# A change to a kernel

A Trainium2 kernel in raw Bass. Each change is traced through the code before it is run; then its result is given, and at the end why.

## The inputs

From the reference program:

~~~python
D_MODEL = 1024
BATCH = 1
SEQ = 256
DEPTH = 2
HEAD_DIM = 64
N_MIXERS = 2
DSW_GROUPS = ((128, 1), (512, 4), (2048, 16))
DSW_N_GROUPS = len(DSW_GROUPS)
DSW_HEADS_PER_GROUP = D_MODEL // (2 * HEAD_DIM)
DSW_HEADS = DSW_N_GROUPS * DSW_HEADS_PER_GROUP
DSW_OUT_WIDTH = DSW_HEADS_PER_GROUP * HEAD_DIM
MOBA_HEADS = D_MODEL // HEAD_DIM
MOBA_BLOCK = 256
MOBA_TOPK = 3
MOBA_Q_CHUNK = 32
D_FF = 4 * D_MODEL
REL_BUCKETS = 32
REL_MAX_DISTANCE = 2048
BIAS_HEADS = max(DSW_HEADS, MOBA_HEADS)
N_A_LAYERS = (DEPTH + 1) // 2
N_B_LAYERS = DEPTH // 2
EPS = 1e-6
NEG = -1e30
SCALE = HEAD_DIM ** -0.5
CTX_LEN = 256
GRID_W = 64
ROPE_THETA = 10000.0
QBLK = 128
A_HEADS = (D_MODEL // 2) // HEAD_DIM
A_KV_HEADS = A_HEADS // 4
A_WIDTH = A_HEADS * HEAD_DIM
B_WIDTH = D_MODEL - A_WIDTH
CONV_WIDTH = 31
AB_IN = A_WIDTH + 2 * A_KV_HEADS * HEAD_DIM + 2 * B_WIDTH
C_HEADS = (D_MODEL // 2) // HEAD_DIM
C_KV_HEADS = C_HEADS // 4
C_WIDTH = C_HEADS * HEAD_DIM
WINDOW = 128
def setup_inputs(seed=0):
    out = dict(first_inputs(seed))
    for name, value in second_inputs(seed + 1).items():
        if name != "x":
            out[name + "_2"] = value
    return out
def setup_inputs(seed=0):
    import zlib
    import numpy as np
    out = dict(_drawn_inputs(seed))
    spreads = {}
    factors = {'norm_mix': 4.647,
     'norm_ffn': 3.232,
     'a_q_gain': 8.0,
     'a_k_gain': 8.0,
     'b_q_gain': 8.0,
     'b_k_gain': 8.0,
     'ctx_2': 3.723,
     'mod_b_2': 2.802,
     'ln1_g_2': 8.0,
     'ln2_g_2': 5.759,
     'q_norm_a_2': 8.0,
     'k_norm_a_2': 8.0,
     'conv_b_2': 8.0,
     'conv_ln_g_2': 8.0,
     'conv_ln_b_2': 8.0,
     'q_norm_c_2': 8.0,
     'k_norm_c_2': 22.826,
     'sink_c_2': 8.0,
     'pool_scale_2': 8.0,
     'rt_grp_b_2': 8.0,
     'rt_exp_b_2': 8.0}
    for name, (base, spread) in spreads.items():
        noise = np.random.default_rng([zlib.crc32(name.encode()), seed]).standard_normal(out[name].shape)
        drawn = base * np.exp(spread * noise) if base else spread * noise
        out[name] = jnp.asarray(drawn.astype(out[name].dtype))
    for name, factor in factors.items():
        out[name] = (out[name] * factor).astype(out[name].dtype)
    return out
~~~

## The kernel

This version passes the check below. Parts that the changes do not touch are left out, as marked.

~~~python
from contextlib import ExitStack
import numpy as np
import concourse.bass as bass
from concourse import mybir
def Record(**fields):
    return type("Record", (), fields)
F32, I32, U32 = mybir.dt.float32, mybir.dt.int32, mybir.dt.uint32
ALU, ACT, AX = mybir.AluOpType, mybir.ActivationFunctionType, mybir.AxisListType.X
P = 128
D = 1024
KD = D // P
SEQ = CTX = 256
HD = 64
SCALE = HD ** -0.5
EPS = 1e-6
NEG = -1e30
BANK = 512
# ... lines 18 to 20 left out
A_HEADS, B_HEADS = NG * GH, 16
BUCKETS, MAX_DIST = 32, 2048
TOEP = 384
D_FF = 4 * D
FF_TILES = D_FF // BANK
MOD_N = 6 * D // BANK
TAPS = 31
# ... lines 28 to 34 left out
MOD_STEPS = 2 * KD - 1
# ... lines 36 to 57 left out
    parts["slot"] = np.tile(np.arange(CAP), (P, 1))
# ... lines 59 to 61 left out
    parts["first"] = np.tile(EG - np.arange(EG), (P, 1))
    parts["full"] = np.tile(CAP * np.arange(1, FULL + 1), (P, 1))
# ... lines 64 to 69 left out
    col = 0
# ... lines 71 to 74 left out
    table = np.concatenate([np.asarray(a, np.float32).reshape(P, -1) for a in parts.values()], 1)
# ... lines 76 to 83 left out
    diag = np.zeros((BUCKETS, 3 * TOEP), np.float32)
# ... lines 85 to 113 left out
VROWS = _row
N_VLOADS = len(VEC) + 8
N_VACT = 8
# ... lines 117 to 120 left out
        self.used, self.next = [0] * RING, 0
    def tiles(self, n, trips=1):
# ... lines 123 to 133 left out
    def __init__(self, eng, sem, start=0):
        self.eng, self.sem, self.n = eng, sem, start
# ... lines 136 to 138 left out
    def wait(self):
        self.eng.wait_ge(self.sem, self.n)
def build(nc, ins, out):
    ctx = ExitStack()
    with ctx:
# ... lines 144 to 146 left out
        def sem(name):
            return ctx.enter_context(nc.semaphore(name))
# ... lines 149 to 151 left out
        def shared(kind, **totals):
            if kind not in kinds:
                kinds[kind] = (sems(kind, " ".join(totals)), {n: 0 for n in totals})
            sem_set, base = kinds[kind]
            before = Record(**base)
            for n, total in totals.items():
                base[n] += total
            return sem_set, before
# ... lines 160 to 162 left out
        hx = sb("hx", [P, 2, D])
        xn = sb("xn", [P, 2, D])
# ... lines 165 to 169 left out
        convw = sb("convw", [P, 4, TAPS])
# ... lines 171 to 173 left out
        small = sb("small", [P, 144])
# ... lines 175 to 177 left out
        PS = ctx.enter_context(nc.psum_tensor("PS", [P, 8, BANK], F32))
        def C(name):
            a, b = CONST[name]
            return const[:, a:b]
        ident = C("ident")
# ... lines 183 to 192 left out
        XL = area(0, KD, SEQ)
        def vcol(name, i=0, n=1):
            return vec[:, VEC[name] + i:VEC[name] + i + n]
        def w8(tile, n=BANK):
            return ring[:, tile.slot, 0:KD * n].rearrange("p (k n) -> p k n", k=KD)
# ... lines 198 to 204 left out
        R = Ring()
        T_aqkv = R.tiles(9)
        T_awo = R.tiles(1)
        T_ffn = [None, None]
# ... lines 209 to 229 left out
        full = [sem(f"tile_full{s}") for s in range(RING)]
        used = [sem(f"tile_used{s}") for s in range(RING)]
        def use(tile, i=0):
            return i * tile.per + tile.first
        def tile_full(eng, tile, i=0):
# ... lines 235 to 253 stand in the diff
            for s, v in events:
                eng.wait_ge(s, v)
        def pe_norm(pe, n):
            for t in range(2):
                pe.wait_ge(n.s.norm, n.b.norm + t + 1)
                for k in range(KD):
                    col = (k % 2) * SEQ + t * P
# ... lines 261 to 271 stand in the diff
            for s, v in n.ready:
                act.wait_ge(s, v)
# ... lines 274 to 280 left out
        def act_norm(act, n, table_ready=()):
            act_norm_sums(act, n)
            at(act, *table_ready)
            norm_out(act, n, 0)
# ... lines 285 to 293 left out
        def dve_norm(dve, n, between=None):
            dve_norm_rows(dve, n)
            if between:
                between()
            norm_out(dve, n, 1)
        def norm_out(eng, n, half):
            for k in range(4 * half, 4 * half + 4):
                if k % 2 == 0:
                    eng.wait_ge(n.s.turned, n.b.turned + k // 2 + 1)
                src, dst = PS[:, n.bank + k // 2, (k % 2) * SEQ:(k % 2 + 1) * SEQ], n.dst[:, k, :]
# ... lines 304 to 323 stand in the diff
                unit.last = not hold and (u == len(units) - 1 or units[u + 1].tile is not unit.tile)
                if unit.last:
                    unit.done = (used[unit.tile.slot], unit.tile.first + 1)
                else:
                    products += 1
                    unit.done = (s.product, b.product + products)
                unit.free = []
                if unit.qk:
                    unit.n, n_qk = n_qk, n_qk + 1
                    unit.free.append((s.norm, b.norm + n_qk))
                if unit.v is not None:
                    n_v += 1
                    unit.free.append((s.value, b.value + n_v))
            q.qks = [u for u in units if u.qk]
            q.done = [(s.out, b.out + n_qk), (s.value, b.value + n_v)]
            return q
        def unit(tile, t, width=BANK, qk=None, v=None, v_src=0):
# ... lines 341 to 357 stand in the diff
            if between:
                between()
            if waiting:
                pe_turn_heads(pe, q, waiting)
        def pe_turn_heads(pe, q, w):
# ... lines 363 to 368 left out
            mm.then_inc(q.s.turned, 1)
        def act_qkv(act, q):
            waiting = []
            for u, w in enumerate(q.units):
# ... lines 373 to 379 stand in the diff
                        act.wait_ge(q.s.sum, q.b.sum + w.n - 1)
# ... lines 381 to 387 stand in the diff
                    waiting.append(w)
            if waiting:
                act_heads_out(act, q, waiting.pop())
        def act_heads_out(act, q, w):
            act.wait_ge(q.s.turned, q.b.turned + w.n + 1)
# ... lines 393 to 397 left out
        def stat(i, n):
            return small[:, 16 + (i * 2 + n % 2) * 8:24 + (i * 2 + n % 2) * 8]
        def dve_qkv(dve, q, between=None):
            own = own_steps(dve)
            for u, w in enumerate(q.units):
# ... lines 403 to 418 left out
                if w.qk.rope is None:
                    for c in range(w.qk.dup):
                        ins = dve.tensor_tensor(dst[:, :, c, :], src, inv, ALU.mult)
# ... lines 422 to 436 left out
                for c in range(w.qk.dup):
                    ins = dve.tensor_tensor(dst[:, :, c, :], r[1], r[2], ALU.add)
# ... lines 439 to 441 left out
        def paired_attention(steps, ready, probs, turned, turned_bank, score_bank, score_bufs, out_bank, biased=True,
                             sinks=None):
# ... lines 444 to 459 left out
        def pe_pairs(pe, a, between=None):
# ... lines 461 to 507 left out
        def act_pairs(act, a, between=None):
# ... lines 509 to 537 left out
        def dve_pairs(dve, a, between=None):
# ... lines 539 to 581 left out
        def proj_stage(src, units, ready, temp=None, bank=lambda u: u % 8):
# ... lines 583 to 594 left out
        def pe_proj(pe, x, first=0):
            at(pe, *x.ready)
            for u, w in enumerate(x.units):
                if u < first:
                    continue
                tile_full(pe, w.tile)
                if u >= 8:
                    pe.wait_ge(x.s.added, x.b.added + u - 7)
                for i, (k, rhs) in enumerate(w.terms):
                    mm = pe.matmul(PS[:, x.bank(u), :], x.src(k)[:, w.t * P:(w.t + 1) * P], rhs,
                                   start=(i == 0), stop=(i == len(w.terms) - 1))
                mm.then_inc(w.done[0], 1)
        def pe_proj_part(pe, x, u, first, last):
            w = x.units[u]
            tile_full(pe, w.tile)
            for i in range(first, last):
                k, rhs = w.terms[i]
                mm = pe.matmul(PS[:, x.bank(u), :], x.src(k)[:, w.t * P:(w.t + 1) * P], rhs,
                               start=(i == 0), stop=(i == len(w.terms) - 1))
            if last == len(w.terms):
                mm.then_inc(w.done[0], 1)
        def dve_proj(dve, x, units=None):
            for u, w in enumerate(x.units):
                if units is not None and u not in units:
                    continue
                gated = x.temp[:, u % 2, :]
                at(dve, w.done)
                src = PS[:, x.bank(u), :]
                if w.gate is not None:
                    dve.tensor_tensor(gated, src, w.gate, ALU.mult).then_inc(x.s.gated, 1)
# ... lines 625 to 641 stand in the diff
                    if not isinstance(j, int) or j:
                        pe.wait_ge(s.relu, b0.relu + 2 * j - 1 + b)
                    for c in (2 * b, 2 * b + 1):
                        for k in range(KD):
# ... lines 646 to 652 stand in the diff
                for t in range(2):
                    for h in range(2):
                        for c in range(4):
# ... lines 656 to 661 stand in the diff
                for tile in tiles:
                    tile_used(pe, tile, i)
                for g in range(4):
                    mm = pe.matmul(PS[32 * g:32 * g + 32, 2 + half, :], ones[:, 0:32], macc[half][:, g, :],
# ... lines 666 to 673 stand in the diff
            for j in range(1, FF_TILES - 3):
# ... lines 675 to 696 left out
        def act_ffn(act, f, tail=None):
            s, b0 = f.s, f.b
            for j in range(FF_TILES):
                if tail and j == FF_TILES - 1:
                    act.wait_ge(s.mod_sum, b0.mod_sum + MOD_N // 2)
                    tail()
                tile, i = ffn_tile(f.t, j)
                for b in range(2):
# ... lines 705 to 715 stand in the diff
                    dve.wait_ge(s.relu, b0.relu + 2 * j + b + 1)
                    dve.tensor_tensor(hiddenT[:, j % 2, 2 * b:2 * b + 2, :].rearrange("p a b -> p (a b)"),
                                      relu[:, b, :], relu[:, b, :], ALU.mult).then_inc(s.hidden, 1)
            def mod_part(r, b, tile, i, ks):
                base = b0.mod_step + (2 * r + b) * MOD_STEPS
                for k in ks:
                    for v in range(2):
# ... lines 723 to 725 left out
                        else:
                            dve.wait_ge(s.mod_step, base + n - 1)
                            ins = dve.scalar_tensor_tensor(acc, w, silu_c[:, k, v:v + 1], acc, ALU.mult, ALU.add)
# ... lines 729 to 749 left out
            if rows:
                rows()
# ... lines 752 to 762 stand in the diff
                if r:
                    pool.wait_ge(s.mod_row, b0.mod_row + r)
                for b in range(2):
                    cols = slice((2 * r + b) * BANK, (2 * r + b + 1) * BANK)
                    pool.dma_start(modbias[64 * b:64 * b + 64, :],
                                   ins["mod_b_2"][f.l:f.l + 1, cols].to_broadcast([64, BANK])).then_inc(s.mod_bias, 16)
                pool.wait_ge(s.mod_row, b0.mod_row + r + 1)
                for b in range(2):
                    cols = slice((2 * r + b) * BANK, (2 * r + b + 1) * BANK)
                    pool.dma_start(mod_d[f.l, :, cols], modrow[64 * b:64 * b + 64:32, :]).then_inc(s.mod_out, 16)
# ... lines 773 to 779 stand in the diff
            for t in range(2):
# ... lines 781 to 787 stand in the diff
                for t in range(2):
                    scores, values, keys = [], [[], []], P * (t + 1)
                    for g in range(groups):
                        c = g * GH // 2 + p
                        for u in range(2):
                            half = slice(u * HD, (u + 1) * HD)
                            scores.append((u, g * keys, qkT[half, c, t * P:(t + 1) * P], qkT[half, k_pair0 + c, 0:keys]))
                            values[u] += [v[:, kt, (2 * c + u) * HD:(2 * c + u + 1) * HD] for kt in range(t + 1)]
                    steps.append(Record(scores=scores, values=values, width=groups * keys,
                                         bias=[bias_of(p, u)[:, :, SEQ - keys:SEQ] for u in range(2)],
# ... lines 798 to 806 left out
        at_a = paired_attention(
            paired_steps(GH // 2, NG, 12, v_a, lambda p, u: bias_bufs_a[p % 3][:, u],
                         lambda p: [(s_bias[p % 3], 32 * (p // 3 + 1))], ot_a),
            q_a.done, lambda i, u: area(W0 + 1536 * (i % 2) + 768 * u, 768)[:, 0:NG * P * (i % 2 + 1)],
            [area(W0 + 3072, wide)], lambda j: 4, lambda i, u: 2 * u, 1, 7)
# ... lines 812 to 822 stand in the diff
            for t in range(2):
# ... lines 824 to 830 stand in the diff
                         lambda p, u: bias_bufs_b[p // 4][:, 2 * (p % 4) + u:2 * (p % 4) + u + 1],
# ... lines 832 to 835 left out
        pr_b = proj_stage(lambda k: ot_b[:, k, :], [
# ... lines 837 to 844 stand in the diff
                for k in range(KD):
# ... lines 846 to 1074 left out
        def dve_moe(dve, m, first=None, after=None):
# ... lines 1076 to 1095 left out
            do(dve.tensor_tensor(m.gmark, m.gmark, over(C("first"), shape, 1), ALU.mult))
# ... lines 1097 to 1119 left out
            dve.tensor_tensor(m.slot_hot, over(C("slot"), [P, n, CAP], 1), over(pos, [P, n, CAP], 2),
                              ALU.is_equal).then_inc(s.placed, 1)
# ... lines 1122 to 1131 left out
                row_done(dve.tensor_scalar(m.row[:, first:last], PS[:, 7, first:last], -2.0, C("half"),
                                           ALU.mult, ALU.add))
# ... lines 1134 to 1147 left out
                do(dve.tensor_tensor(marks, over(pos, [P, n, full], 2), over(C("full")[:, 0:full], [P, n, full], 1),
                                     ALU.is_ge))
# ... lines 1150 to 1159 left out
                dve.tensor_tensor(m.slot_hot, over(C("slot"), [P, n, CAP], 1), over(slot, [P, n, CAP], 2),
                                  ALU.is_equal).then_inc(s.placed, 1)
# ... lines 1162 to 1326 left out
        s_mod = sems("mod", "rows turned copied gain")
# ... lines 1328 to 1347 left out
        def grouped_steps(tiles, out, keys_of, bias_of=None):
# ... lines 1349 to 1375 left out
        s_conv = sems("conv", "w_rows w_turned w_ready taps diagonal product evicted part pooled mean centred squared var root inverse scaled out")
# ... lines 1377 to 1382 left out
        L.at = second_attention(grouped_steps(4, ot_ab, lambda t: (0, 512) if t < 2 else (SEQ, SEQ + CTX)),
                                L.qc.done + L.q.done + glu_done, 6, biased=False)
# ... lines 1385 to 1389 left out
        L.pr = proj_stage(lambda k: ot_ab[:, k, :] if k < 4 else MT[:, k, :], out_units(T_abo, (2, 3), (0, 1)),
                          L.at.done, temp=area(12288, 2, BANK))
# ... lines 1392 to 1399 left out
        units = attention_units(T_cd[0], T_cd[1], (0, 1), (0, 1, 2, 3), "q_norm_c_2", "k_norm_c_2")
# ... lines 1401 to 1411 left out
        L.at = second_attention(
            grouped_steps(2, MT1, lambda t: (0, 512), lambda t: band[:, t:t + 1, :]),
            L.q.done + [(s_band.loaded, 16), (s_nsinks, 1)], 7,
            sinks=lambda p, u, sign: sinks[:, (1 - sign) // 2, 2 * p:2 * p + 2][:, u if isinstance(u, slice) else slice(u, u + 1)])
        L.pr = proj_stage(lambda k: MT1[:, k, :], out_units(T_cdo, (0, 1)), L.at.done + [(s_pool.out, 4)])
# ... lines 1417 to 1494 left out
        convrows = modacc[0:TAPS, 1, :]
        s_out = sem("out_stored")
        vrows = arena[0:VROWS, 11264:11264 + P]
        table = arena[0:BUCKETS, 11400:11400 + A_HEADS]
        diag = arena[0:BUCKETS, 16000:16000 + 3 * TOEP]
# ... lines 1500 to 1514 left out
        s_vrows_pool = sem("vec_rows_loaded_by_pool")
# ... lines 1516 to 1534 left out
        def _(sp):
            def load(tile, src, i=0):
                assert tile.first or isinstance(i, int)
                if tile.first:
                    sp.wait_ge(used[tile.slot], use(tile, i))
                kk, n = src.shape[1], src.shape[2]
                sp.dma_start(ring[:, tile.slot, 0:kk * n].rearrange("p (k n) -> p k n", k=kk), src)\
                    .then_inc(full[tile.slot], 16)
            def columns(w, n, width=BANK):
                c = slice(n, n + width) if isinstance(n, int) else bass.ds(n, width)
                return w[:, c].rearrange("(k p) n -> p k n", p=P)
            def ffn_loads(l, T):
# ... lines 1547 to 1560 left out
                load(T.tail[4], columns(w1, (FF_TILES - 1) * BANK))
                load(T.tail[5], rows(FF_TILES - 2))
# ... lines 1563 to 1569 stand in the diff
            load(T_awo[0], ins["a_w_o"][0].rearrange("(k p) n -> p k n", p=P))
            ffn_loads(0, T_ffn[0])
# ... lines 1572 to 1631 left out
            for n, t in enumerate(combine_order(2)):
                sp.wait_ge(moes[1].s.combined, moes[1].b.combined + n + 1)
                sp.dma_start(out[0][t * P:(t + 1) * P, :], hx[:, t, :]).then_inc(s_out, 16)
            sp.wait_ge(s_out, 32)
# ... lines 1636 to 1669 stand in the diff
                if slot >= 6 and slot % 4 == 2 and p < KD:
# ... lines 1671 to 1679 stand in the diff
            at(pe, *mod_ready, (s_conv.w_ready, 1))
# ... lines 1681 to 1775 left out
        def _(act):
            vector_loads(act, s_vfirst, slice(0, 1))
            vector_loads(act, s_vrows, slice(1, N_VACT))
            act.dma_start(diag, ins["shape_diag"]).then_inc(s_diag, 16)
            act.dma_start(table, ins["rel_bias"]).then_inc(s_diag, 16)
# ... lines 1781 to 1800 stand in the diff
            act_ffn(act, f_b, tail=ctx_sums)
# ... lines 1802 to 1885 left out
        def _(dve):
            dve.memset(silu_c[:, :, :], 0.0).then_inc(s_set, 1)
            dve.memset(ones, 1.0).then_inc(s_set, 1)
            def vectors():
# ... lines 1890 to 1896 stand in the diff
            for brow, rows, part in ((browA, A_HEADS, 1), (browB, B_HEADS, 2)):
                dve.scalar_tensor_tensor(brow, PS[0:rows, 7, 0:TOEP], 1 / SCALE,
                                         diag[0:rows, part * TOEP:(part + 1) * TOEP], ALU.mult, ALU.add)\
# ... lines 1900 to 1908 stand in the diff
                dve.wait_ge(s_mod.copied, l + 1)
                for j in range(2):
                    for which in range(2):
                        sc = l * 96 + j * 48 + 24 * which + 8
# ... lines 1913 to 1927 stand in the diff
                for v in range(2):
                    gain = rope_gain[:, v, :]
                    tab = rope_tab[:, v, 0, :].rearrange("p (t d) -> p t d", t=2)
                    dve.tensor_tensor(tab, rope_src[:, 0, :].rearrange("p (t d) -> p t d", t=2),
                                      gain.unsqueeze(1).to_broadcast([P, 2, HD]), ALU.mult).then_inc(L.s.rope_ready, 1)
# ... lines 1933 to 2025 left out
        def _(pool):
# ... lines 2027 to 2037 left out
            def bias_load_b(half):
# ... lines 2039 to 2045 stand in the diff
            bias_load_a(2)
            pool.wait_ge(at_a.s.top, at_a.b.top + 4)
            bias_load_a(3)
            bias_store(browB, bias_b)
            pool_ffn(pool, f_a)
# ... lines 2051 to 2061 stand in the diff
            L0, L1 = second
            def rope_loads(L, q_name, k_name):
# ... lines 2064 to 2100 left out
def kernel(**inputs):
# ... lines 2102 to 2104 left out
    table, diag, rope, window, band = shape_constants()
    arrays = {name: np.ascontiguousarray(a) for name, a in inputs.items()}
    arrays.update(shape_table=table, shape_diag=diag, shape_rope=rope, shape_window=window, shape_pool=band)
    ins = {name: nc.dram_tensor(name, a.shape, mybir.dt.from_np(a.dtype), kind="ExternalInput").ap()
# ... lines 2109 to 2112 left out
~~~

## The check

Each version is built for the chip and then run in the instruction-level simulator with its race detector on. The run must end, and the outputs must be finite and agree with the reference within bounds. A version can fail by a data race, a semaphore race, a deadlock, NaN or inf, wrong values, a read of memory that it has not written, or a refusal by the build. The simulator fills memory that was never written with NaN and refuses most reads of bytes that still belong to an earlier tile.

## Change 1, to the kernel above

~~~diff
--- before.py
+++ after.py
@@ -235,19 +235,29 @@
             eng.wait_ge(full[tile.slot], (use(tile, i) + 1) * 16)
         def tile_used(eng, tile, i=0):
             eng.wait_ge(used[tile.slot], use(tile, i) + 1)
-        s_const, s_x = sem("const_loaded"), sem("x_loaded")
+        s_const, s_x, s_half = sem("const_loaded"), sem("x_loaded"), sem("first_weight_half_loaded")
         s_set = sem("silu_zeroed_ones_set")
         s_own = sem("vector_own_step")
         s_vrows, s_vT, s_vec, s_silu = sem("vec_rows_loaded"), sem("vec_transposed"), sem("vec_ready"), sem("silu_ready")
         s_diag, s_brow, s_bsb, s_bd = sem("diag_loaded"), sem("bias_rows"), sem("bias_rows_ready"), sem("bias_stored")
         def norm_stage(src, dst, gain, shift, ready, bank=0, col=0, spare=None):
-            s, b = shared("norm", squares=2, root=2, norm=2, turned=4, out=8)
+            s, b = shared("norm", squares=2, root=2, norm=2, turned=4, out_act=4, out_dve=4)
             return Record(src=src, dst=dst, gain=gain, shift=shift, ready=ready, s=s, b=b, bank=bank,
                            squares=[xn[:, t] if spare is None else spare for t in range(2)],
                            total=small[:, col:col + 2], root=small[:, col + 4:col + 6],
                            inverse=small[:, col + 6:col + 8],
-                           turned=(s.turned, b.turned + 4), done=[(s.out, b.out + 8)],
+                           turned=(s.turned, b.turned + 4),
+                           done=[(s.out_act, b.out_act + 4), (s.out_dve, b.out_dve + 4)],
                            read=[(s.norm, b.norm + 2), (s.squares, b.squares + 2)])
+        def raw_norm_stage(src, gain, added, order, banks, col, inverse_col):
+            rooted = int(order is BY_TOKENS)
+            s, b = shared("norm", squares=2, root=rooted, norm=rooted, turned=4, out_act=2, out_dve=2)
+            return Record(src=src, gain=gain, added=added, order=order, banks=banks, s=s, b=b,
+                          total=small[:, col:col + 2], eps2=small[:, col + 2:col + 4], root=small[:, col + 4:col + 6],
+                          inverse=small[:, inverse_col:inverse_col + 2],
+                          first=[(s.out_dve, b.out_dve + 1), (s.out_act, b.out_act + 1)],
+                          done=[(s.out_dve, b.out_dve + 2), (s.out_act, b.out_act + 2)],
+                          squared=[(s.squares, b.squares + 2)])
         def own_steps(dve):
             return counts.setdefault("own", Count(dve, s_own))
         def at(eng, *events):
@@ -261,11 +271,52 @@
                     mm = pe.transpose(PS[:, n.bank + k // 2, col:col + P], xn[:, t, k * P:(k + 1) * P], ident)
                     if t == 1 and k % 2:
                         mm.then_inc(n.s.turned, 1)
+        def pe_raw_turn(pe, n, i):
+            t, h = n.order[i]
+            at(pe, *n.added(t, h))
+            for k in range(4):
+                mm = pe.transpose(PS[:, n.banks[i], k * P:(k + 1) * P],
+                                  n.src[:, t, (4 * h + k) * P:(4 * h + k + 1) * P], ident)
+            mm.then_inc(n.s.turned, 1)
+        def act_raw_out(act, n, i):
+            t, h = n.order[i]
+            act.wait_ge(n.s.turned, n.b.turned + i + 1)
+            for k in range(4):
+                out = act.activation(XL[:, 4 * h + k, t * P:(t + 1) * P], PS[:, n.banks[i], k * P:(k + 1) * P],
+                                     ACT.Copy, scale=n.gain[:, 4 * h + k:4 * h + k + 1])
+            out.then_inc(n.s.out_act, 1)
+        def dve_raw_out(dve, n, i):
+            t, h = n.order[i]
+            dve.wait_ge(n.s.turned, n.b.turned + i + 1)
+            dve.tensor_tensor(XL[:, 4 * h:4 * h + 4, t * P:(t + 1) * P],
+                              PS[:, n.banks[i], :].rearrange("p (k t) -> p k t", k=4),
+                              n.gain[:, 4 * h:4 * h + 4].unsqueeze(2).to_broadcast([P, 4, P]), ALU.mult)\
+               .then_inc(n.s.out_dve, 1)
+        def act_raw_square(act, n, t):
+            for h in range(2):
+                at(act, *n.added(t, h))
+            act.activation(xn[:, t], n.src[:, t], ACT.Square, accum_out=n.total[:, t:t + 1]).then_inc(n.s.squares, 1)
+        def act_raw_root(act, n):
+            act.wait_ge(n.s.squares, n.b.squares + 2)
+            root(act, n.root, n.total, D).then_inc(n.s.root, 1)
+        def dve_raw_scales(dve, n):
+            dve.wait_ge(n.s.root, n.b.root + 1)
+            own = own_steps(dve)
+            own(dve.tensor_scalar(n.eps2, n.total, EPS / D, EPS * EPS, ALU.mult, ALU.add))
+            dve.reciprocal(n.inverse, n.root).then_inc(n.s.norm, 1)
+            own.wait()
+        def dve_raw_square_inverse(dve, n):
+            dve.wait_ge(n.s.squares, n.b.squares + 2)
+            own = own_steps(dve)
+            own(dve.tensor_scalar(n.eps2, n.total, 1.0 / D, EPS, ALU.mult, ALU.add))
+            own.wait()
+            own(dve.reciprocal(n.inverse, n.eps2))
+            own.wait()
         def pe_awake(pe, bank, n):
             for _ in range(n):
                 pe.matmul(PS[:, bank, :], ones, const[:, 0:BANK], start=True, stop=True)
-        def root(act, dst, total, n):
-            return act.activation(dst, total, ACT.Sqrt, bias=C("eps"), scale=1.0 / n)
+        def root(act, dst, total, n, eps=None):
+            return act.activation(dst, total, ACT.Sqrt, bias=C("eps") if eps is None else eps, scale=1.0 / n)
         def act_root_table(act):
             act.activation(small[:, 15:16], C("eps"), ACT.Sqrt)
         def act_norm_sums(act, n, tiles=(0, 1)):
@@ -304,20 +355,20 @@
                 g, b = n.gain[:, k:k + 1], None if n.shift is None else n.shift[:, k:k + 1]
                 if half == 0:
                     if b is None:
-                        eng.activation(dst, src, ACT.Copy, scale=g).then_inc(n.s.out, 1)
+                        eng.activation(dst, src, ACT.Copy, scale=g).then_inc(n.s.out_act, 1)
                     else:
-                        eng.activation(dst, src, ACT.Identity, scale=g, bias=b).then_inc(n.s.out, 1)
+                        eng.activation(dst, src, ACT.Identity, scale=g, bias=b).then_inc(n.s.out_act, 1)
                 elif b is None:
-                    eng.tensor_scalar(dst, src, g, None, ALU.mult).then_inc(n.s.out, 1)
+                    eng.tensor_scalar(dst, src, g, None, ALU.mult).then_inc(n.s.out_dve, 1)
                 else:
-                    eng.tensor_scalar(dst, src, g, b, ALU.mult, ALU.add).then_inc(n.s.out, 1)
-        def qkv_stage(src, units, normed, squares, rotated=None, hold=False):
+                    eng.tensor_scalar(dst, src, g, b, ALU.mult, ALU.add).then_inc(n.s.out_dve, 1)
+        def qkv_stage(src, units, normed, squares, rotated=None, hold=False, raw=None, halves=None):
             n = sum(bool(w.qk) for w in units)
             released = 0 if hold else len({id(w.tile) for w in units})
             s, b = shared("heads", product=len(units) - released, square=n, sum=n,
                           root=n, norm=n, turned=n, out=n, value=sum(w.v is not None for w in units))
             q = Record(src=src, units=units, normed=normed, squares=squares, rotated=rotated,
-                        s=s, b=b)
+                        s=s, b=b, raw=raw, halves=halves)
             products = n_qk = n_v = 0
             for u, unit in enumerate(units):
                 unit.first = u == 0 or units[u - 1].tile is not unit.tile
@@ -341,17 +392,29 @@
             return Record(tile=tile, t=t, width=width, qk=qk, v=v, v_src=v_src)
         def heads(n, dst, gain=None, rope=None, dup=1):
             return Record(n=n, dst=dst, gain=gain, rope=rope, dup=dup, pairs=n * dup // 2)
-        def pe_qkv(pe, q, between=None):
+        def pe_qkv(pe, q, between=None, behind=None):
             waiting = None
             for u, w in enumerate(q.units):
-                if w.first:
+                split = u == 0 and q.halves is not None
+                if split:
+                    at(pe, q.halves)
+                elif w.first:
                     tile_full(pe, w.tile)
                 if u >= 4:
                     at(pe, *q.units[u - 4].free)
+                if q.raw is not None and u < 2:
+                    at(pe, *(q.raw.done if u else q.raw.first))
                 for k in range(KD):
+                    if k == KD // 2 and u == 0 and q.raw is not None:
+                        pe_raw_turn(pe, q.raw, 2)
+                        pe_raw_turn(pe, q.raw, 3)
+                        if split:
+                            tile_full(pe, w.tile)
                     mm = pe.matmul(PS[:, u % 4, 0:w.width], q.src[:, k, w.t * P:(w.t + 1) * P],
                                    w8(w.tile, w.width)[:, k, :], start=(k == 0), stop=(k == KD - 1))
                 mm.then_inc(w.done[0], 1)
+                if behind and u == 0:
+                    behind()
                 if waiting:
                     pe_turn_heads(pe, q, waiting)
                 waiting = w if w.qk else None
@@ -373,7 +436,11 @@
                 at(act, w.done)
                 if w.v is not None:
                     n = w.width - w.v_src
-                    act.copy(w.v, PS[:, u % 4, w.v_src:w.v_src + n]).then_inc(q.s.value, 1)
+                    src = PS[:, u % 4, w.v_src:w.v_src + n]
+                    if q.raw is None:
+                        act.copy(w.v, src).then_inc(q.s.value, 1)
+                    else:
+                        act.activation(w.v, src, ACT.Copy, scale=q.raw.inverse[:, w.t:w.t + 1]).then_inc(q.s.value, 1)
                 if w.qk:
                     n = w.qk.n * HD
                     if w.n >= 2:
@@ -381,7 +448,10 @@
                     act.activation(q.squares[:, w.n % 2, 0:n], PS[:, u % 4, 0:n], ACT.Square)\
                        .then_inc(q.s.square, 1)
                     act.wait_ge(q.s.sum, q.b.sum + w.n + 1)
-                    root(act, stat(2, w.n)[:, 0:w.qk.n], stat(0, w.n)[:, 0:w.qk.n], HD).then_inc(q.s.root, 1)
+                    if q.raw is not None and w.n == 0:
+                        act.wait_ge(q.raw.s.norm, q.raw.b.norm + 1)
+                    root(act, stat(2, w.n)[:, 0:w.qk.n], stat(0, w.n)[:, 0:w.qk.n], HD,
+                         None if q.raw is None else q.raw.eps2[:, w.t:w.t + 1]).then_inc(q.s.root, 1)
                 if waiting:
                     act_heads_out(act, q, waiting.pop())
                 if w.qk:
@@ -625,17 +695,34 @@
                     dve.wait_ge(x.s.gated, x.b.gated + u + 1)
                     src = gated
                 dve.tensor_tensor(w.res, w.res, src, ALU.add).then_inc(x.s.added, 1)
-        def ffn_stage(l, tiles, ready):
+        def ffn_stage(l, tiles, raw):
             two, pairs = 2 * FF_TILES, MOD_N // 2
-            s, b = shared("mlp", w1=FF_TILES, relu=two, hidden=two, added=4, mod_step=2 * pairs * MOD_STEPS,
+            s, b = shared("mlp", product=FF_TILES + 3, relu=two, hidden=two, added=4, mod_step=2 * pairs * MOD_STEPS,
                           mod_sum=pairs, mod_row=pairs, mod_bias=32 * pairs, mod_out=32 * pairs)
-            return Record(l=l, t=tiles, ready=ready, s=s, b=b, done=[(s.added, b.added + 4)],
+            return Record(l=l, t=tiles, raw=raw, s=s, b=b, done=[(s.added, b.added + 4)],
                            mod_stored=[(s.mod_out, b.mod_out + 32 * pairs)])
         hiddenT = area(5120, 2, 4, 2 * P)
         relu = area(4096, 2, BANK)
         macc = (modacc[:, :, :], xn[:, :, :].rearrange("p a (b c) -> p (a b) c", c=BANK))
-        def pe_ffn(pe, f, tail=None):
+        def pe_ffn(pe, f, tail=None, rows_turned=None):
             s, b0 = f.s, f.b
+            def w1_first(tile):
+                def part(c, ks):
+                    for k in ks:
+                        mm = pe.matmul(PS[:, c // 2, (c % 2) * 2 * P:(c % 2 + 1) * 2 * P],
+                                       w8(tile)[:, k, c * P:(c + 1) * P], XL[:, k, :],
+                                       start=(k == 0), stop=(k == KD - 1))
+                    return mm
+                tile_full(pe, tile)
+                at(pe, *f.raw.first)
+                part(0, range(KD // 2))
+                part(2, range(KD // 2))
+                pe_raw_turn(pe, f.raw, 3)
+                at(pe, *f.raw.done)
+                part(0, range(KD // 2, KD))
+                part(1, range(KD)).then_inc(s.product, 1)
+                part(2, range(KD // 2, KD))
+                part(3, range(KD)).then_inc(used[tile.slot], 1)
             def w1(tile, j, i=0):
                 tile_full(pe, tile, i)
                 for b in range(2):
@@ -646,7 +733,7 @@
                             mm = pe.matmul(PS[:, b, (c % 2) * 2 * P:(c % 2 + 1) * 2 * P],
                                            w8(tile)[:, k, c * P:(c + 1) * P], XL[:, k, :],
                                            start=(k == 0), stop=(k == KD - 1))
-                    mm.then_inc(used[tile.slot] if b else s.w1, 1)
+                    mm.then_inc(used[tile.slot] if b else s.product, 1)
             def w2(tile, j, half, i=0, first=False, last=False):
                 tile_full(pe, tile, i)
                 pe.wait_ge(s.hidden, b0.hidden + 2 * (j + 1))
@@ -656,6 +743,10 @@
                             mm = pe.matmul(PS[:, 4 + 2 * t + h, :], hiddenT[:, half, c, t * P:(t + 1) * P],
                                            w4(tile)[:, c, h * BANK:(h + 1) * BANK],
                                            start=first and c == 0, stop=last and c == 3)
+                        if last and (t, h) != (1, 1):
+                            mm.then_inc(s.product, 1)
+                        if last and rows_turned and (t, h) == (1, 0):
+                            rows_turned()
                 mm.then_inc(used[tile.slot], 1)
             def mod_sums(r, half, tiles, i):
                 pe.wait_ge(s.mod_step, b0.mod_step + 2 * MOD_STEPS * (r + 1))
@@ -666,8 +757,7 @@
                                    start=True, stop=True)
                 mm.then_inc(s.mod_sum, 1)
             T = f.t
-            at(pe, *f.ready)
-            w1(T.head[0], 0)
+            w1_first(T.head[0])
             w1(T.head[1], 1)
             w2(T.head[4], 0, 0, first=True)
             mod_sums(0, 0, T.head[2:4], 0)
@@ -705,11 +795,11 @@
                     if b:
                         tile_used(act, tile, i)
                     else:
-                        act.wait_ge(s.w1, b0.w1 + j + 1)
+                        act.wait_ge(s.product, b0.product + j + 1)
                     if j:
                         act.wait_ge(s.hidden, b0.hidden + 2 * j - 1 + b)
                     act.activation(relu[:, b, :], PS[:, b, :], ACT.Relu).then_inc(s.relu, 1)
-        def dve_ffn(dve, f, rows=None, tail=None):
+        def dve_ffn(dve, f, rows=None, tail=None, before_last=None):
             s, b0 = f.s, f.b
             def hidden_out(j):
                 for b in range(2):
@@ -752,11 +842,18 @@
             hidden_out(FF_TILES - 1)
             if tail:
                 tail()
-            tile_used(dve, f.t.tail[6])
+            dve_raw_square_inverse(dve, f.raw)
             for t in range(2):
                 for h in range(2):
+                    if (t, h) == (1, 1):
+                        if before_last:
+                            before_last()
+                        tile_used(dve, f.t.tail[6])
+                    else:
+                        dve.wait_ge(s.product, b0.product + FF_TILES + 2 * t + h + 1)
                     r = hx[:, t, h * BANK:(h + 1) * BANK]
-                    dve.tensor_tensor(r, r, PS[:, 4 + 2 * t + h, :], ALU.add).then_inc(s.added, 1)
+                    dve.scalar_tensor_tensor(r, PS[:, 4 + 2 * t + h, :], f.raw.inverse[:, t:t + 1], r,
+                                             ALU.mult, ALU.add).then_inc(s.added, 1)
         def pool_ffn(pool, f):
             s, b0 = f.s, f.b
             for r in range(MOD_N // 2):
@@ -773,7 +870,8 @@
         QK0, W0 = 2048, 12288
         qkT = area(QK0, 24, SEQ)
         qkv_bufs = dict(normed=area(W0, 3, BANK), squares=area(W0 + 1536, 2, BANK))
-        n_a1 = norm_stage(hx, XL, vcol("norm_mix", 0, 8), None, [(s_x, 16)])
+        BY_TOKENS, BY_HALVES = ((0, 0), (0, 1), (1, 0), (1, 1)), ((0, 0), (1, 0), (0, 1), (1, 1))
+        n_a1 = raw_norm_stage(hx, vcol("norm_mix", 0, 8), lambda t, h: [(s_x, 16)], BY_TOKENS, (0, 1, 2, 3), 0, 6)
         v_a = area(8192, 2, A_HEADS * HD)
         units = []
         for n in range(9):
@@ -781,7 +879,7 @@
                 dst = qkT[:, 4 * n:4 * n + 4, t * P:(t + 1) * P] if n < 6 else None
                 units.append(unit(T_aqkv[n], t, qk=heads(8, dst, vcol("a_q_gain" if n < 3 else "a_k_gain")) if n < 6
                                   else None, v=v_a[:, t, (n - 6) * BANK:(n - 5) * BANK] if n >= 6 else None))
-        q_a = qkv_stage(XL, units, **qkv_bufs)
+        q_a = qkv_stage(XL, units, raw=n_a1, halves=(s_half, 16), **qkv_bufs)
         def paired_steps(pairs, groups, k_pair0, v, bias_of, ready_of, out):
             steps = []
             for p in range(pairs):
@@ -812,11 +910,13 @@
         at_a.turned_free = lambda j, bank: at_a.copies_to[j - 1] + min(bank + 1, at_a.copies[j - 1]) if j else 0
         pr_a = proj_stage(lambda k: ot_a[:, k, :], [
             Record(tile=T_awo[0], t=t, terms=[(k, w4(T_awo[0])[:, k, h * BANK:(h + 1) * BANK]) for k in range(4)],
-                    res=hx[:, t, h * BANK:(h + 1) * BANK], gate=None) for t in range(2) for h in range(2)],
+                    res=hx[:, t, h * BANK:(h + 1) * BANK], gate=None) for h in range(2) for t in range(2)],
             at_a.done)
-        n_a2 = norm_stage(hx, XL, vcol("norm_ffn", 0, 8), None, pr_a.done)
-        f_a = ffn_stage(0, T_ffn[0], n_a2.done)
-        n_b1 = norm_stage(hx, XL, vcol("norm_mix", 8, 8), None, f_a.done)
+        n_a2 = raw_norm_stage(hx, vcol("norm_ffn", 0, 8), lambda t, h: [(pr_a.s.added, pr_a.b.added + 2 * h + t + 1)],
+                              BY_HALVES, (4, 5, 6, 7), 8, 12)
+        f_a = ffn_stage(0, T_ffn[0], n_a2)
+        n_b1 = raw_norm_stage(hx, vcol("norm_mix", 8, 8), lambda t, h: [(f_a.s.added, f_a.b.added + 2 * t + h + 1)],
+                              BY_TOKENS, (0, 1, 2, 3), 0, 6)
         v_b = area(6144, 2, D)
         units = []
         for n in range(6):
@@ -824,7 +924,7 @@
                 dst = qkT[:, 4 * n:4 * n + 4, t * P:(t + 1) * P] if n < 4 else None
                 units.append(unit(T_bqkv[n], t, qk=heads(8, dst, vcol("b_q_gain" if n < 2 else "b_k_gain")) if n < 4
                                   else None, v=v_b[:, t, (n - 4) * BANK:(n - 3) * BANK] if n >= 4 else None))
-        q_b = qkv_stage(XL, units, **qkv_bufs)
+        q_b = qkv_stage(XL, units, raw=n_b1, **qkv_bufs)
         ot_b = area(8192, 8, SEQ)
         at_b = paired_attention(
             paired_steps(B_HEADS // 2, 1, 8, v_b,
@@ -837,8 +937,9 @@
             Record(tile=T_bwo[h], t=t, terms=[(k, w8(T_bwo[h])[:, k, :]) for k in range(8)],
                     res=hx[:, t, h * BANK:(h + 1) * BANK], gate=None) for h in range(2) for t in range(2)],
             at_b.done, bank=lambda u: u if u else 6)
-        n_b2 = norm_stage(hx, XL, vcol("norm_ffn", 8, 8), None, pr_b.done)
-        f_b = ffn_stage(1, T_ffn[1], n_b2.done)
+        n_b2 = raw_norm_stage(hx, vcol("norm_ffn", 8, 8), lambda t, h: [(pr_b.s.added, pr_b.b.added + 2 * h + t + 1)],
+                              BY_HALVES, (4, 5, 6, 7), 8, 12)
+        f_b = ffn_stage(1, T_ffn[1], n_b2)
         def pe_logits(pe, m, tiles):
             pe.wait_ge(m.s.weights, m.b.weights + 64)
             for t in tiles:
@@ -1563,7 +1664,10 @@
                 load(T.tail[6], rows(FF_TILES - 1))
             sp.dma_start(hx[:, :, :], ins["x"][0].rearrange("(t p) d -> p t d", p=P)).then_inc(s_x, 16)
             sp.dma_start(const[:, :], ins["shape_table"]).then_inc(s_const, 16)
-            load(T_aqkv[0], columns(ins["a_w_qkv"][0], 0))
+            first = columns(ins["a_w_qkv"][0], 0)
+            for half, landed in ((0, s_half), (1, full[T_aqkv[0].slot])):
+                ks = slice(half * KD // 2, (half + 1) * KD // 2)
+                sp.dma_start(w8(T_aqkv[0])[:, ks, :], first[:, ks, :]).then_inc(landed, 16)
             sp.wait_ge(s_diag, 32)
             for n in range(1, 9):
                 load(T_aqkv[n], columns(ins["a_w_qkv"][0], n * BANK))
@@ -1636,34 +1740,46 @@
         @block.tensor
         def _(pe):
             pe.wait_ge(s_const, 16)
-            pe_norm(pe, n_a1)
             pe.wait_ge(s_vfirst, 16)
             pe.transpose(PS[:, 5, 0:FIRST], vrows[0:FIRST], ident[0:FIRST, 0:FIRST]).then_inc(s_vT, 1)
-            pe.wait_ge(s_vrows, 16 * (N_VACT - 1))
-            pe.wait_ge(s_vrows_pool, 16 * (N_VLOADS - N_VACT))
-            pe.transpose(PS[:, 4, 0:VROWS], vrows, ident[0:VROWS, 0:VROWS]).then_inc(s_vT, 1)
-            pe.wait_ge(s_diag, 32)
-            pe.matmul(PS[0:A_HEADS, 7, 0:TOEP], table, diag[:, 0:TOEP], start=True, stop=True).then_inc(s_brow, 1)
-            at(pe, *n_a1.done)
-            pe_qkv(pe, q_a)
+            pe_raw_turn(pe, n_a1, 0)
+            pe_raw_turn(pe, n_a1, 1)
+            def vectors_and_bias_rows():
+                pe.wait_ge(s_vrows, 16 * (N_VACT - 1))
+                pe.wait_ge(s_vrows_pool, 16 * (N_VLOADS - N_VACT))
+                pe.transpose(PS[:, 4, 0:VROWS], vrows, ident[0:VROWS, 0:VROWS]).then_inc(s_vT, 1)
+                pe.wait_ge(s_diag, 32)
+                pe.matmul(PS[0:A_HEADS, 7, 0:TOEP], table, diag[:, 0:TOEP], start=True, stop=True)\
+                  .then_inc(s_brow, 1)
+                pe.wait_ge(s_vec, 2)
+                pe.wait_ge(s_bsb, 2)
+            pe_qkv(pe, q_a, behind=vectors_and_bias_rows)
             pe_pairs(pe, at_a)
-            pe_proj(pe, pr_a)
-            pe_awake(pe, 5, 3)
-            pe_norm(pe, n_a2)
+            def proj_into_ffn(pr, n, first):
+                at(pe, *pr.ready)
+                for u in range(first, 3):
+                    pe_proj_part(pe, pr, u, 0, len(pr.units[u].terms))
+                pe_raw_turn(pe, n, 0)
+                pe_raw_turn(pe, n, 1)
+                pe_proj_part(pe, pr, 3, 0, len(pr.units[3].terms))
+                pe_raw_turn(pe, n, 2)
+            proj_into_ffn(pr_a, n_a2, 0)
             pe.wait_ge(s_silu, 2)
-            pe_ffn(pe, f_a)
             def turn_mod(l, bank):
                 pe.wait_ge(s_mod.rows, 16 * (l + 1))
                 pe.transpose(PS[:, bank, 0:96], modrows[0:96, l, :], ident[0:96, 0:96]).then_inc(s_mod.turned, 1)
-            pe_awake(pe, 0, 4)
-            pe_norm(pe, n_b1)
-            turn_mod(0, 6)
-            pe.wait_ge(s_conv.w_rows, 16)
-            for c in range(4):
-                mm = pe.transpose(PS[:, 7, c * TAPS:(c + 1) * TAPS], convrows[:, c * P:(c + 1) * P],
-                                  ident[0:TAPS, 0:TAPS])
-            mm.then_inc(s_conv.w_turned, 1)
-            at(pe, *n_b1.done)
+            def turn_first_mod():
+                turn_mod(0, 2)
+                pe.wait_ge(s_conv.w_rows, 16)
+                for c in range(4):
+                    mm = pe.transpose(PS[:, 3, c * TAPS:(c + 1) * TAPS], convrows[:, c * P:(c + 1) * P],
+                                      ident[0:TAPS, 0:TAPS])
+                mm.then_inc(s_conv.w_turned, 1)
+            def turn_rows():
+                pe_raw_turn(pe, n_b1, 0)
+                pe_raw_turn(pe, n_b1, 1)
+            pe_ffn(pe, f_a, tail=turn_first_mod, rows_turned=turn_rows)
+            at(pe, (s_mod.copied, 1), (s_conv.w_ready, 1))
             pe_qkv(pe, q_b)
             def first_unit(slot):
                 p = (slot - 6) // 4
@@ -1671,9 +1787,7 @@
                     pe.wait_ge(at_b.s.out, at_b.b.out + 2 * p + 1)
                     pe_proj_part(pe, pr_b, 0, p, p + 1)
             pe_pairs(pe, at_b, between=first_unit)
-            pe_proj(pe, pr_b, first=1)
-            pe_awake(pe, 5, 3)
-            pe_norm(pe, n_b2)
+            proj_into_ffn(pr_b, n_b2, 1)
             L0, L1 = second
             def ctx_norm():
                 pe_norm(pe, L0.nc)
@@ -1781,20 +1895,31 @@
             act.wait_ge(s_set, 1)
             act.activation(small[:, 15:16], silu_c[:, 0, 0:1], ACT.Sqrt)
             act.wait_ge(s_const, 16)
-            act_norm(act, n_a1, table_ready=[(s_vec, 1)])
+            def raw_rows(n):
+                act_raw_square(act, n, 0)
+                act_raw_out(act, n, 1)
+                act_raw_square(act, n, 1)
+                act_raw_root(act, n)
+                act_raw_out(act, n, 3)
+            act.wait_ge(s_vec, 1)
+            raw_rows(n_a1)
             act.wait_ge(s_vec, 2)
             for j, name in enumerate(("c_2", "c_ctx_2")):
                 act.activation(silu_c[:, :, j], vcol(name, 0, KD), ACT.Silu).then_inc(s_silu, 1)
             act_qkv(act, q_a)
             act_pairs(act, at_a)
+            def raw_halves(n):
+                act_raw_out(act, n, 1)
+                act_raw_out(act, n, 2)
+                for t in range(2):
+                    act_raw_square(act, n, t)
+            raw_halves(n_a2)
+            act_ffn(act, f_a)
             act_root_table(act)
-            act_norm(act, n_a2)
-            act_ffn(act, f_a)
-            act_norm(act, n_b1)
+            raw_rows(n_b1)
             act_qkv(act, q_b)
             act_pairs(act, at_b)
-            act_root_table(act)
-            act_norm(act, n_b2)
+            raw_halves(n_b2)
             L0, L1 = second
             def ctx_sums():
                 act_norm_sums(act, L0.nc)
@@ -1890,7 +2015,10 @@
                 dve.wait_ge(s_vT, 1)
                 dve.tensor_copy(vec[:, 0:FIRST], PS[:, 5, 0:FIRST]).then_inc(s_vec, 1)
                 dve.wait_ge(s_vec, 1)
-            dve_norm(dve, n_a1, between=vectors)
+            vectors()
+            dve_raw_out(dve, n_a1, 0)
+            dve_raw_out(dve, n_a1, 2)
+            dve_raw_scales(dve, n_a1)
             dve.wait_ge(s_vT, 2)
             dve.tensor_copy(vec[:, FIRST:], PS[:, 4, FIRST:VROWS]).then_inc(s_vec, 1)
             dve.wait_ge(s_brow, 1)
@@ -1900,9 +2028,12 @@
                    .then_inc(s_bsb, 1)
             dve_qkv(dve, q_a)
             dve_pairs(dve, at_a)
-            dve_proj(dve, pr_a)
-            dve_norm(dve, n_a2)
-            dve_ffn(dve, f_a)
+            def proj_into_ffn(pr, n):
+                dve_proj(dve, pr, (0, 1, 2))
+                dve_raw_out(dve, n, 0)
+                dve_proj(dve, pr, (3,))
+                dve_raw_out(dve, n, 3)
+            proj_into_ffn(pr_a, n_a2)
             def modulation(l, bank):
                 dve.wait_ge(s_mod.turned, l + 1)
                 dve.tensor_copy(modT[:, l * 96:(l + 1) * 96], PS[:, bank, 0:96]).then_inc(s_mod.copied, 1)
@@ -1913,15 +2044,17 @@
                         dve.scalar_tensor_tensor(gain_of(l, j, which), modT[:, sc:sc + KD], 1.0,
                                                  vcol(("ln1_g_2", "ln2_g_2")[which], l * KD, KD), ALU.add, ALU.mult)\
                            .then_inc(s_mod.gain, 1)
-            dve_norm(dve, n_b1)
-            modulation(0, 6)
-            dve.wait_ge(s_conv.w_turned, 1)
-            dve.tensor_copy(convw[:, :, :], PS[:, 7, 0:4 * TAPS].rearrange("p (c k) -> p c k", c=4))\
-               .then_inc(s_conv.w_ready, 1)
+            def first_modulation():
+                modulation(0, 2)
+                dve.wait_ge(s_conv.w_turned, 1)
+                dve.tensor_copy(convw[:, :, :], PS[:, 3, 0:4 * TAPS].rearrange("p (c k) -> p c k", c=4))\
+                   .then_inc(s_conv.w_ready, 1)
+            dve_ffn(dve, f_a, tail=first_modulation, before_last=lambda: dve_raw_out(dve, n_b1, 0))
+            dve_raw_out(dve, n_b1, 2)
+            dve_raw_scales(dve, n_b1)
             dve_qkv(dve, q_b)
             dve_pairs(dve, at_b)
-            dve_proj(dve, pr_b)
-            dve_norm(dve, n_b2)
+            proj_into_ffn(pr_b, n_b2)
             L0, L1 = second
             def rope_tables(L):
                 dve.wait_ge(L.s.rope_loaded, L.b.rope_loaded + 48)
@@ -2039,7 +2172,7 @@
                 pool.dma_start(bias_bufs_b[half], bias_b[8 * half:8 * half + 8].rearrange("h p k -> p h k"))\
                     .then_inc(s_bias[half], 16)
             pool.wait_ge(s_bd, 16)
-            at(pool, *n_a1.done)
+            at(pool, *n_a1.squared)
             bias_load_a(0)
             bias_load_a(1)
             at(pool, *q_a.done)
@@ -2051,11 +2184,11 @@
             def mod_rows(l):
                 pool.dma_start(modrows[0:96, l, :], mod_d[l].rearrange("j (r c) -> (j r) c", c=P))\
                     .then_inc(s_mod.rows, 16)
-            at(pool, *f_a.mod_stored, *f_a.done)
+            at(pool, *f_a.mod_stored)
             mod_rows(0)
             pool.dma_start(convrows, ins["conv_w_2"][0]).then_inc(s_conv.w_rows, 16)
             pool.wait_ge(s_bd, 32)
-            at(pool, *n_b1.done)
+            at(pool, *n_b1.squared)
             bias_load_b(0)
             at(pool, *q_b.done)
             bias_load_b(1)
~~~

### Trace

1. Hunks in order.
   - Semaphores: `s_half` is added; norm `out` becomes `out_act` and `out_dve`; `raw_norm_stage` is new, on columns of `small`.
   - Raw helpers: transposes straight from `hx`, gain on eviction into `XL`, squares into `xn`, reciprocals into `small`.
   - `norm_out` and `qkv_stage`: split semaphore names, `raw` and `halves`. `pe_qkv`: turns 2 and 3 inside unit 0, plus a `behind` hook. `act_qkv`: `inverse` scale and `eps2` bias.
   - FFN: `w1` semaphore becomes `product` (FF_TILES+3), `w1_first`, `rows_turned`, scaled residual add.
   - Stages: raw orders and banks; `pr_a` reordered to h then t.
   - SP: first weight tile in two DMAs. PE, ACT, DVE: new sequences, conv and mod turns moved to banks 2 and 3. Pool: `squared` waits, `f_a.done` dropped.

2. Is the deferred scale right? A head needs raw/sqrt(mean + EPS*(total/D+EPS)). `eps2` is `total*EPS/D + EPS*EPS`, which is equal. The values get `inverse` = 1/root. The FFN squares its relu, so it needs 1/(total/D+EPS), which `dve_raw_square_inverse` forms. Gains multiply per channel before the product. The algebra holds.

3. Norm counts. A raw stage has four `pe_raw_turn` increments against `turned=4`. ACT does two outs and DVE two, against 2 and 2. Squares are two. `root` and `norm` are incremented only for BY_TOKENS, where `rooted`=1. The names passed to `shared` match those of `norm_stage`, so the base dictionary is complete.

4. Start of q_a. Turns 0 and 1 fill banks 0 and 1 with (t0,h0) and (t0,h1). DVE evicts 0, ACT evicts 1. Unit 0 writes bank 0 after `at(pe, *(q.raw.done if u else q.raw.first))`, which is out_dve+1 and out_act+1: both readers are finished and XL t0 is complete. At k=4 turns 2 and 3 go to banks 2 and 3, so the open group in bank 0 keeps its has_written bits. Unit 1 waits `done`, meaning all of t1, and so bank 2 is read before unit 2. Weight k 0..3 is covered by `s_half` 16, k 4..7 by `tile_full` at 16 on its own semaphore. The two DMAs do not share a count.

5. Can the `behind` hook deadlock? PE waits `s_vec` 2 and `s_bsb` 2. DVE reaches them after raw_out 0, raw_out 2 and `dve_raw_scales`. Raw_out 2 needs turned 3, issued inside unit 0 before the hook. `dve_raw_scales` needs ACT's root, which needs squares from `s_x` and turn 1. No edge returns to the hook. The `vrows` transpose uses bank 4 and the bias rows bank 7; both are evicted before PE goes on to head turns. The vrows columns 11264.., table 11400.. and diag 16000.. miss v_a (8192..11264) and the qkv buffers (12288..14848).

6. ACT in q_a. It waits `q.raw.s.norm` +1 before the first root. That increment sits on `reciprocal`, behind the `eps2` instruction in DVE's strict FIFO, so `eps2` and `inverse` are both written. Value units come later. Scale and bias are [P,1] SBUF operands, legal for ACTIVATE.

7. Projection into FFN. `pr_a` unit u = 2h+t, and `added` +2h+t+1 agrees. Turns: 0 needs added 1, 1 needs added 2, 2 needs added 3, 3 needs added 4 in `w1_first`. DVE does units 0..2, out 0, unit 3, out 3; PE does products 0..2, turns 0 and 1, product 3, turn 2. No cycle appears. Banks 4..7 take the turns; `pr_b` unit 0 sits in bank 6, and turn 2 into bank 6 waits added 3, so it was read. Does an early XL write hit `ot_a`, still read by product 3? `ot_b` at 8192.. is clear; the place of `ot_a` is in a left-out line.

8. `w1_first`. `first` for BY_HALVES is (0,0) by DVE and (1,0) by ACT: k 0..3 for both tokens. Part 0 opens in bank 0 and part 2 in bank 1; part 1 starts with its clear only after part 0 finishes, and part 3 only after part 2. The zero-region rule is respected. Banks 0 and 1 were read, as added 3 was waited. The product count is one per j, FF_TILES in all. `w2` into banks 4..7 comes after `raw.done`, so the evictions are over.

9. `xn` now takes ACT squares for n_a2 while `macc[1]` is the same memory. Do DVE mod steps race with it? The first sums are `mod_sums(0, 0, ...)`, half 0, which is `modacc`. Half 1 would follow tile 0's hidden step, which waits for relu, issued behind the squares on ACT. The exact DVE order is in left-out lines, yet the printed order favours this.

10. Last FFN tile. PE increments product at (0,0), (0,1), (1,0) to +FF_TILES+1, +2, +3, then calls `turn_rows`. DVE waits `FF_TILES + 2*t + h + 1`: 1, 2, 3. The turns need added 1 and 2, which DVE gives from products 1 and 2. `before_last` waits turned 1, then `tile_used` for (1,1). Bank 0's relu read precedes the hidden wait in `w2`. XL readers, all w1 products, are done by then. The accumulating groups are in banks 4..7, turns in 0 and 1.

11. `first_modulation` runs before those adds and needs PE's `tail`. If PE's tail stood after the last w2, `turn_rows` would block it. Its call site is left out. ACT's tail precedes its last relu and DVE's precedes its adds, so a tail ahead of the last w2 fits. Banks 2 and 3 are free, since `mod_rows` waits all mod stores; turns 2 and 3 of n_b1 wait `s_mod.copied` and `s_conv.w_ready`.

12. Pool. PE no longer reads `xn`, so `squared` covers a bias buffer laid over it. For n_b1 the second square waits added (1,1), hence the whole FFN and DVE's conv copy. `convrows` lies in `modacc`, whose sums precede the stores. Dropping `f_a.done` is a risk if `modrows` overlays live FFN buffers; its place is left out.

13. `small`: n_b1 uses 0..7, f_a's total and inverse are 8..9 and 12..13, scratch 15, stats from 16. The ctx sums in f_b's tail would clobber 8..9 with column 8; that argument is not printed, and moving n_b2 to 8 suits a ctx stage at 0. The final add reads one PSUM input, legal on DVE.

14. Weighing: no fault follows from printed lines. The riskiest new access is the turn of n_b1 into bank 0 during the last w2, closed by `pe.wait_ge(s.hidden, b0.hidden + 2 * (j + 1))` and the `added` waits. The residual risks are the tail position and unseen overlays. The forecast is a pass.

Verdict before the run: it passes the check (chance of passing: 77 in 100).

### Result

The version passed the check. It also gave the right result on a Trainium2 chip.

## Why change 1 passed

A near version failed with a data race:

~~~text
RaceCondition: Single-core race (core 0)
WRITE(small) without proper synchronization with prior op WRITE(small) which is Activation instruction #129, but this WRITE is only synchronized with Activation instructions through #128.
Prior Instruction I-5688 : ACT Activation out=[dt.float32@small_set+15:[[144, 128], [1, 1]]] in=[dt.float32@const_set+899:[[902, 128], [1, 1]], 0, 1, 0] func=ActivationFunctionType.Sqrt 
Current Instruction I-7507 : DVE Reciprocal wait:S[vector_own_step]>=22 out=[dt.float32@small_set+14:[[144, 128], [1, 2]]] in=[dt.float32@small_set+10:[[144, 128], [1, 2]]]  update:S[vector_own_step]++1
~~~

From that version to this one (the hunks that bear on the fault; one other is left out):

~~~diff
--- before.py
+++ after.py
@@ -250,9 +250,10 @@
                            done=[(s.out_act, b.out_act + 4), (s.out_dve, b.out_dve + 4)],
                            read=[(s.norm, b.norm + 2), (s.squares, b.squares + 2)])
-        def raw_norm_stage(src, gain, added, order, banks, col):
-            s, b = shared("norm", squares=2, root=1, norm=1, turned=4, out_act=2, out_dve=2)
+        def raw_norm_stage(src, gain, added, order, banks, col, inverse_col):
+            rooted = int(order is BY_TOKENS)
+            s, b = shared("norm", squares=2, root=rooted, norm=rooted, turned=4, out_act=2, out_dve=2)
             return Record(src=src, gain=gain, added=added, order=order, banks=banks, s=s, b=b,
                           total=small[:, col:col + 2], eps2=small[:, col + 2:col + 4], root=small[:, col + 4:col + 6],
-                          inverse=small[:, col + 6:col + 8],
+                          inverse=small[:, inverse_col:inverse_col + 2],
                           first=[(s.out_dve, b.out_dve + 1), (s.out_act, b.out_act + 1)],
                           done=[(s.out_dve, b.out_dve + 2), (s.out_act, b.out_act + 2)],
@@ -913,8 +914,8 @@
             at_a.done)
         n_a2 = raw_norm_stage(hx, vcol("norm_ffn", 0, 8), lambda t, h: [(pr_a.s.added, pr_a.b.added + 2 * h + t + 1)],
-                              BY_HALVES, (4, 5, 6, 7), 8)
+                              BY_HALVES, (4, 5, 6, 7), 8, 12)
         f_a = ffn_stage(0, T_ffn[0], n_a2)
         n_b1 = raw_norm_stage(hx, vcol("norm_mix", 8, 8), lambda t, h: [(f_a.s.added, f_a.b.added + 2 * t + h + 1)],
-                              BY_TOKENS, (0, 1, 2, 3), 0)
+                              BY_TOKENS, (0, 1, 2, 3), 0, 6)
         v_b = area(6144, 2, D)
         units = []
@@ -938,5 +939,5 @@
             at_b.done, bank=lambda u: u if u else 6)
         n_b2 = raw_norm_stage(hx, vcol("norm_ffn", 8, 8), lambda t, h: [(pr_b.s.added, pr_b.b.added + 2 * h + t + 1)],
-                              BY_HALVES, (4, 5, 6, 7), 8)
+                              BY_HALVES, (4, 5, 6, 7), 8, 12)
         f_b = ffn_stage(1, T_ffn[1], n_b2)
         def pe_logits(pe, m, tiles):
~~~

The easiest place to break is the allocation inside `small`. The near version put the inverse at `small[:, col + 6:col + 8]`. For the two FFN stages, with col 8, that is columns 14 and 15. `act_root_table` writes its dummy result to `small[:, 15:16]` and increments no semaphore.

The message names this overlap. An ACT Sqrt reads const and writes `small_set+15`, and a DVE Reciprocal writes `small_set+14` for two columns, reading `small_set+10`, the `eps2` of col 8. The DVE instruction is ordered after ACT instruction #128 only, and the table load is #129. That fits `act_root_table(act)` right after `act_ffn(act, f_a)`, against `dve_raw_square_inverse` in `dve_ffn`; the exact call is likely, as the message does not name it.

The new argument 12 gives columns 12 and 13. These are the `root` slot of col 8, unused for BY_HALVES stages because `raw_halves` never calls `act_raw_root`. Of the writes printed, only the table loads then touch column 15; the columns of the ctx norm stage are in left-out lines. The BY_TOKENS stages keep column 6, that is 6 and 7, as before.

The deciding rule comes from the message: two writes of the same bytes by different engines must be ordered. `rooted` also makes the root and norm totals match the printed increments: one per BY_TOKENS stage, none per BY_HALVES stage. A total of 1 there with these calls would leave n_b1 waiting for a count that is not reached.

The trace in hindsight. The forecast was right. Step 13 decided it, but only partly: it lists inverse at 12..13 and scratch at 15 without asking what writes column 15, when, or whether the inverse could touch it. It also omits `eps2` at 10..11. Step 3 counted root and norm correctly. Steps 7, 9, 11 and 12 lean on left-out lines: the place of `ot_a`, DVE's mod order, the tail call and the place of `modrows`. Step 13 guesses the ctx column. The pass shows no fault from these in the simulator, and the chip run gave the right result; neither run shows the lines themselves.

To carry over. When a record of small statistics is placed at a new column, list every column range it gives and compare them with single-column scratch writes, such as an activation-table preload, that signal no semaphore.
